# A change to a kernel

A Trainium2 kernel in raw Bass. Each change is traced through the code before it is run; then its result is given, and at the end why.

## The inputs

From the reference program:

~~~python
D_MODEL = 1024
BATCH = 1
SEQ = 512
DEPTH = 2
DEC_BATCH = 1
DEC_SEQ = 32
PAST_LEN = 256
CHUNK = 64
N_A_LAYERS = DEPTH // 2
N_B_LAYERS = DEPTH - N_A_LAYERS
CONV_CH = D_MODEL
CONV_WIDTH = 31
N_HEADS = 16
QK_NOPE = 64
QK_ROPE = 32
V_HEAD = 64
KV_LORA = 256
Q_LORA = 512
ROPE_THETA = 10000.0
QBLOCK = 128
NORM_EPS = 1e-6
ATTN_SCALE = 1.0 / math.sqrt(QK_NOPE + QK_ROPE)
kernel_name = 'yoco_conformer_conv_mla_stream_step'
_drawn_inputs = setup_inputs
def setup_inputs(seed: int = 0) -> dict:
    key = jax.random.key(seed)
    ks = jax.random.split(key, 24)
    f32 = jnp.float32
    nrm = lambda k, shape, fan: jax.random.normal(k, shape, f32) * (fan ** -0.5)
    gain = lambda k, shape: 1.0 + 0.05 * jax.random.normal(k, shape, f32)
    small = lambda k, shape: 0.02 * jax.random.normal(k, shape, f32)
    return {
        'x_prompt': jax.random.normal(ks[0], (BATCH, SEQ, D_MODEL), f32),
        'x_sample': jax.random.normal(ks[1], (DEC_BATCH, DEC_SEQ, D_MODEL), f32),
        'state_conv': jax.random.normal(ks[2], (N_A_LAYERS, DEC_BATCH, CONV_WIDTH - 1, CONV_CH), f32),
        'cache_kv_latent': jax.random.normal(ks[3], (DEC_BATCH, PAST_LEN, KV_LORA), f32),
        'cache_k_rope': jax.random.normal(ks[4], (DEC_BATCH, PAST_LEN, QK_ROPE), f32),
        'g_pre': gain(ks[5], (DEPTH, D_MODEL)),
        'g_post': gain(ks[6], (DEPTH, D_MODEL)),
        'w_a_in': nrm(ks[7], (N_A_LAYERS, D_MODEL, 3 * CONV_CH), D_MODEL),
        'w_a_dw': nrm(ks[8], (N_A_LAYERS, CONV_WIDTH, CONV_CH), CONV_WIDTH),
        'b_a_dw': small(ks[9], (N_A_LAYERS, CONV_CH)),
        'g_a_ln': gain(ks[10], (N_A_LAYERS, CONV_CH)),
        'b_a_ln': small(ks[11], (N_A_LAYERS, CONV_CH)),
        'w_a_out': nrm(ks[12], (N_A_LAYERS, CONV_CH, D_MODEL), CONV_CH),
        'g_kv_in': gain(ks[13], (D_MODEL,)),
        'w_kv_a': nrm(ks[14], (D_MODEL, KV_LORA + QK_ROPE), D_MODEL),
        'g_kv_a': gain(ks[15], (KV_LORA,)),
        'w_kv_b': nrm(ks[16], (KV_LORA, N_HEADS * (QK_NOPE + V_HEAD)), KV_LORA),
        'w_b_in': nrm(ks[17], (N_B_LAYERS, D_MODEL, Q_LORA + N_HEADS * V_HEAD), D_MODEL),
        'g_q_a': gain(ks[18], (N_B_LAYERS, Q_LORA)),
        'w_q_b': nrm(ks[19], (N_B_LAYERS, Q_LORA, N_HEADS * (QK_NOPE + QK_ROPE)), Q_LORA),
        'w_b_out': nrm(ks[20], (N_B_LAYERS, N_HEADS * V_HEAD, D_MODEL), N_HEADS * V_HEAD),
    }
def setup_inputs(seed=0):
    import zlib
    import numpy as np
    out = dict(_drawn_inputs(seed))
    spreads = {}
    factors = {}
    for name, (base, spread) in spreads.items():
        noise = np.random.default_rng([zlib.crc32(name.encode()), seed]).standard_normal(out[name].shape)
        drawn = base * np.exp(spread * noise) if base else spread * noise
        out[name] = __import__('jax').numpy.asarray(drawn.astype(out[name].dtype))
    for name, factor in factors.items():
        out[name] = (out[name] * factor).astype(out[name].dtype)
    return out
~~~

## The kernel

This version passes the check below. Parts that the changes do not touch are left out, as marked.

~~~python
from contextlib import ExitStack
import concourse.bass as bass
from concourse import mybir
F32 = mybir.dt.float32
F32R = mybir.dt.float32r
BF16 = mybir.dt.bfloat16
ALU = mybir.AluOpType
ACT = mybir.ActivationFunctionType
AX_X = mybir.AxisListType.X
P = 128
D = 1024
KD = D // P
SEQ, DEC, PAST = 512, 32, 256
T = SEQ + DEC
HB = T // 2
NB = 2
# ... lines 17 to 20 left out
HEADS, NOPE, ROPE, VH = 16, 64, 32, 64
# ... lines 22 to 25 left out
WIDTH = 31
HIST = WIDTH - 1
VCOLS = HIST + SEQ + HIST + DEC
CCOLS = VCOLS - HIST
CHUNK = 64
EPS = 1e-6
SCALE = 1.0 / float(NOPE + ROPE) ** 0.5
NEG = -1e30
MROWS = SEQ // P
# ... lines 35 to 40 stand in the diff
def tap_split(j):
# ... lines 42 to 48 stand in the diff
U_AO = U_IN + 8 * KD
# ... lines 50 to 52 left out
U_G = U_Z + 2 * KD
# ... lines 54 to 61 stand in the diff
AO_AFTER = (4, 6, 8, 9, 10)
# ... lines 63 to 66 left out
ZTASK = TASKS3.index(("z", 0, 0))
# ... lines 68 to 74 stand in the diff
    eng = {"rope": "dve", "nope": "act", "k": ("act", "dve")[half], "v": ("dve", "act")[m % 2]}[kind]
# ... lines 76 to 80 left out
QTASKS = max(i for i, t in enumerate(GTASKS) if t[0] in ("rope", "nope")) + 1
# ... lines 82 to 122 left out
V_DW = 32
V_BDW = V_DW + 8 * WIDTH
V_GLN, V_BLN, V_KVIN = V_BDW + 8, V_BDW + 16, V_BDW + 24
# ... lines 126 to 142 left out
def build(nc, x_t, state_t, ckv_t, ckr_t, w_in, w_ao, w_kv, w_bi, w_qb, w_kb, w_bo, vecs_d, cc_d, ss_d, krs_d,
          y_out, conv_out, c_out, kr_out):
    ctx = ExitStack()
    with ctx:
        def sem(name):
            return ctx.enter_context(nc.semaphore(name))
        def keep(name, shape, dt=F32, side="left"):
            return ctx.enter_context(nc.sbuf_tensor(name, shape, dt, side=side))
# ... lines 151 to 153 left out
        xT = keep("xT", [P, KD, T])
        zs = keep("zs", [P, KD, T])
        rlow_hi = keep("rlow_hi", [P, 8, 512], F32R)
        rlow_lo = keep("rlow_lo", [P, 8, 512], F32R)
        stage = keep("stage", [P, STAGES, 512])
        cc = keep("cc", [P, T])
        ss = keep("ss", [P, T])
        kr = keep("kr", [P, KEYS])
# ... lines 162 to 167 stand in the diff
        negmax = keep("negmax", [P, 2, 2])
        rowmax = keep("rowmax", [P, 2, 2])
        rowsum = keep("rowsum", [P, 2, 2])
        rinv = keep("rinv", [P, 2, 2])
        sq = keep("sq", [P, 4, HB], F32, "right")
# ... lines 173 to 175 left out
        right, (y, v, sig, prod, part, ysums, state) = region(
            "right", ("y", [P, KD, T], F32), ("v", [P, 2, VCOLS], F32), ("sig", [P, T], F32),
            ("prod", [P, PRODS, CCOLS], F32), ("part", [P, 2, CCOLS], F32),
            ("ysums", [P, 2, T], F32), ("state", [P, KD, HIST], F32))
# ... lines 180 to 196 left out
        right, (fsq,) = region("right", ("fsq", [P, NB, 6, HB], F32))
# ... lines 198 to 204 left out
        eye = mean_b[:, 0:P]
        ps = ctx.enter_context(nc.psum_tensor("ps", [P, 8, 512], F32))
# ... lines 207 to 210 left out
        cache_in, c_stored = sem("cache_in"), sem("c_stored")
        stage_in = [sem(f"stage_in{i}") for i in range(STAGES)]
        conv_out_done, rope_moved, krows_in, outs_done = (
            sem("conv_out_done"), sem("rope_moved"), sem("krows_in"), sem("outs_done"))
        hi_done = sem("hi_done")
        xsq_done, uhi_done = sem("xsq_done"), sem("uhi_done")
        sqrt_done = sem("sqrt_done")
        sig_done, z_evac, prod_done, ysq_done, gate_done = (
# ... lines 219 to 230 stand in the diff
        tap_done, y_ready = sem("tap_done"), sem("y_ready")
        ln_norm, yz_full = sem("ln_norm"), sem("yz_full")
        h_done, xn_full, xn_lo_dve = sem("h_done"), sem("xn_full"), sem("xn_lo_dve")
        xsum_done, xsum1_done = sem("xsum_done"), sem("xsum1_done")
        osum_done, hsum_done, qsum_done, fsum_done = sem("osum_done"), sem("hsum_done"), sem("qsum_done"), sem("fsum_done")
        kr_done, c_full, qn_full = sem("kr_done"), sem("c_full"), sem("qn_full")
        g_evac_dve, rope_done, max_done, prob_done, pt_evac_dve, att_done = (
            sem("g_evac_dve"), sem("rope_done"), sem("max_done"), sem("prob_done"), sem("pt_evac_dve"), sem("att_done"))
        oo_lo, y_done = sem("oo_lo"), sem("y_done")
        pool_self, y_done_pool = sem("pool_self"), sem("y_done_pool")
# ... lines 241 to 248 stand in the diff
            sem("scores_done"), sem("pt_done"), sem("pv_done"), sem("f_done"), sem("fstat_done"))
        def blk(b):
            return slice(b * HB, (b + 1) * HB)
# ... lines 252 to 256 left out
            return ps[:, 2 * q + b, 512 - HB:512] if b == 0 else ps[:, 2 * q + b, 0:HB]
# ... lines 258 to 263 stand in the diff
            n = unit_cols(u)
# ... lines 265 to 331 left out
        def _(sp):
# ... lines 333 to 376 left out
            for g in range(NG):
# ... lines 378 to 383 left out
                if g:
                    first = U_G + GU * (g + 1)
# ... lines 386 to 399 left out
        def _(act):
            def load_table(func):
                nc.scalar.activation(warm[:], ones[0:1, 0:1], func)
            act.wait_ge(const_set, 1)
            load_table(ACT.Sqrt)
            def xsquare(n):
# ... lines 406 to 422 stand in the diff
            hi(act, 3)
            for n in range(2 * KD):
                b, k = divmod(n, KD)
                act.wait_ge(u_full, n + 1)
                nc.scalar.activation(act_hi[:, k, blk(b)], ps[:, 6 + n % 2, 0:HB], ACT.Copy).then_inc(uhi_done, 1)
                if n < 4:
# ... lines 429 to 436 stand in the diff
                if j >= 2:
                    act.wait_ge(fold_done, folds(max(1, j - 2)))
                nc.scalar.activation(sq[:, 2 * (j % 2):2 * (j % 2) + 2, :], two(y[:, j, :]), ACT.Square).then_inc(ysq_done, 1)
            def tap_product(j, i):
# ... lines 441 to 446 left out
                nc.scalar.activation(prod[:, i % PRODS, :], v[:, j % 2, w:w + CCOLS], ACT.Copy,
                                     scale=vecs[:, V_DW + WIDTH * j + w:V_DW + WIDTH * j + w + 1]).then_inc(prod_done, 1)
# ... lines 449 to 507 left out
            load_table(ACT.Sqrt)
            for i in range(4, KD - 1):
                hi(act, U_AO + i)
            act.wait_ge(fold_done, folds(KD - 3))
# ... lines 512 to 524 stand in the diff
                nc.scalar.activation(y[:, m, blk(b)], ps[:, n % 4, 0:HB], ACT.Square).then_inc(osq_done, 1)
                nc.scalar.activation(zs[:, m, blk(b)], ps[:, n % 4, 0:HB], ACT.Copy).then_inc(o_evac, 1)
            def split_yz(n):
                b, k = divmod(n, KD)
# ... lines 529 to 536 stand in the diff
            load_table(ACT.Silu)
            hi(act, U_AO + KD + AO_EARLY - 1)
            for n in range(2 * KD):
                b, k = divmod(n, KD)
                act.wait_ge(ln_norm, n + 1)
                if n >= 2:
                    act.wait_ge(yz_full, n - 1)
                nc.scalar.activation(silu_out(n), y[:, k, blk(b)], ACT.Silu, bias=vecs[:, V_BLN + k:V_BLN + k + 1],
                                     scale=vecs[:, V_GLN + k:V_GLN + k + 1]).then_inc(ln_silu, 1)
# ... lines 546 to 563 left out
            def evac_p(p):
                kind, m, b = TASKS3[p]
                src = ps[:, p % 4, 0:HB]
# ... lines 567 to 572 left out
                elif m < KL:
                    nc.scalar.activation(y[:, m, blk(b)], src, ACT.Square).then_inc(psq_done, 1)
                    nc.scalar.activation(cf[:, m, blk(b)], src, ACT.Copy).then_inc(p_evac, 1)
                else:
                    if b:
                        act.wait_ge(kr_done, 1)
                    nc.scalar.activation(kr_ps[:], ps[0:2 * ROPE, p % 4, 0:HB], ACT.Copy).then_inc(p_evac, 1)
# ... lines 580 to 593 stand in the diff
            evac_o(13)
# ... lines 595 to 597 left out
            evac_o(14)
# ... lines 599 to 605 stand in the diff
            evac_p(1)
# ... lines 607 to 611 left out
            for i in range(KD + 4, 2 * KD - 1):
# ... lines 613 to 619 stand in the diff
            evac_p(5)
# ... lines 621 to 623 left out
            for k in range(KL):
                nc.scalar.activation(c_hi[:, k, T:KEYS], cf[:, k, T:KEYS], ACT.Copy).then_inc(c_hi_done, 1)
# ... lines 626 to 706 left out
            def evac_f(n):
# ... lines 708 to 711 left out
                nc.scalar.activation(fsq[:, b, m if m < 6 else m - 4, :], ps[:, f_bank(n), 0:HB], ACT.Square).then_inc(fsq_done, 1)
                if n < F_EVACS:
                    nc.scalar.activation(zs[:, m, blk(b)], ps[:, f_bank(n), 0:HB], ACT.Copy,
                                         scale=vecs[:, V_POST1 + m:V_POST1 + m + 1]).then_inc(f_evac, 1)
            act.wait_ge(att_done, NITEM)
            for n in range(len(O_LATE)):
# ... lines 718 to 728 stand in the diff
            def link(ins):
                self_count[0] += 1
                ins.then_inc(dve_self, 1)
# ... lines 732 to 761 stand in the diff
                nc.vector.tensor_tensor(act_lo[:, k, blk(b)], ps[:, 6 + n % 2, 0:HB], act_hi[:, k, blk(b)].bitcast(F32),
                                        ALU.subtract).then_inc(u_lo, 1)
# ... lines 764 to 774 stand in the diff
                                               scalar=vecs[:, V_PRE0 + k:V_PRE0 + k + 1],
                                               in1=stat(N_IN + b), op0=ALU.mult, op1=ALU.mult).then_inc(u_full, 1)
# ... lines 777 to 794 left out
            for j in range(KD):
# ... lines 796 to 801 left out
                for w in range(taps):
# ... lines 803 to 807 left out
                    if w == 0:
                        ins = nc.vector.tensor_scalar(dst, src, tap, vecs[:, V_BDW + j:V_BDW + j + 1], ALU.mult, ALU.add)
                    elif w == 1:
                        ins = nc.vector.tensor_scalar(dst, src, tap, None, ALU.mult)
                    else:
                        dve.wait_ge(tap_done, taps_issued - 1)
                        ins = nc.vector.scalar_tensor_tensor(out=dst, in0=src, scalar=tap, in1=dst,
# ... lines 815 to 826 left out
                ins = finish(outs, acc[0], rest)
                if last:
                    ins.then_inc(tap_done, 1)
# ... lines 830 to 832 left out
                    nc.vector.tensor_tensor(y[:, j, 0:SEQ], outs[0], ps[:, 0, 0:SEQ], ALU.add)
# ... lines 834 to 850 stand in the diff
                dve.wait_ge(gate_done, k + 1)
# ... lines 852 to 869 stand in the diff
                def scale(m):
                    dve.wait_ge(evacuated, count)
                    if m >= 3:
                        dve.wait_ge(done, KD * b + m - 2)
                    return link(nc.vector.scalar_tensor_tensor(
                        out=ps[:, RES_BANKS[b][m % 3], 0:HB], in0=zs[:, m, blk(b)], scalar=vecs[:, gain + m:gain + m + 1],
                        in1=stat(N_O[b]), op0=ALU.mult, op1=ALU.mult))
# ... lines 877 to 884 left out
            def rotate_keys(b):
# ... lines 886 to 888 left out
                dst = kr[2 * ROPE:3 * ROPE, blk(b)]
# ... lines 890 to 907 left out
            for i in range(1, 4):
# ... lines 909 to 916 stand in the diff
# ... lines 917 to 922 left out
# ... lines 923 to 933 stand in the diff
# ... lines 934 to 959 left out
# ... lines 960 to 966 stand in the diff
            variance(N_Q, pair(6), QL)
            for k in range(KL):
# ... lines 969 to 975 stand in the diff
                nc.vector.scalar_tensor_tensor(out=qa[:, k, :], in0=qa[:, k, :], scalar=vecs[:, V_QA + k:V_QA + k + 1],
                                               in1=rstd_b[:], op0=ALU.mult, op1=ALU.mult).then_inc(qn_full, 1)
            def gevac(n):
# ... lines 979 to 982 left out
                bank = task_bank(n)
                dve.wait_ge(g_done, n + 1)
                if kind == "rope":
                    src = ps[:, bank, 0:HB]
# ... lines 987 to 992 left out
                    at = link(nc.vector.tensor_tensor(rope_a[64:128, 1, :], src[0:64], ss[0:64, blk(half)], ALU.mult))
# ... lines 994 to 1068 left out
            for n, (b, k) in enumerate(O_LATE):
# ... lines 1070 to 1072 left out
            for b, more, count in ((0, 2, 4), (1, 2, 8), (0, 4, 10), (0, 2, 12)):
# ... lines 1074 to 1088 stand in the diff
                            op0=ALU.mult, op1=ALU.mult))
# ... lines 1090 to 1092 left out
                    return out, link(nc.vector.tensor_tensor(out, zs[:, m, blk(b)], rstd, ALU.mult))
                following = scale(0)
                for i, m in enumerate(tiles):
                    part_of, at = following
# ... lines 1097 to 1101 left out
        def _(pool):
# ... lines 1103 to 1231 left out
            nc.gpsimd.memset(ident[:], 0.0).then_inc(pool_set, 1)
            pool.wait_ge(pool_set, 3)
            nc.gpsimd.affine_select(out=ident[:], in_=ident[:], compare_op=ALU.not_equal, fill=1.0, base=0,
                                    pattern=[[-1, P]], channel_multiplier=1).then_inc(pool_set, 1)
            for u in range(U_G + KD, UNITS):
                for k in O_EARLY_AT.get({U_BO + 4: 30, U_BO + 5: 31}.get(u), ()):
# ... lines 1238 to 1244 stand in the diff
                for i, m in enumerate(tiles):
                    nc.gpsimd.tensor_tensor(zs[:, m, blk(b)], zs[:, m, blk(b)], rstd_b[:, blk(b)],
                                            ALU.mult).then_inc(pool_self, 1)
                    if i:
                        before = tiles[i - 1]
                        pool.wait_ge(pool_self, base + i)
                        nc.gpsimd.tensor_tensor(xT[:, before, blk(b)], xT[:, before, blk(b)], zs[:, before, blk(b)],
                                                ALU.add).then_inc(y_done_pool, 1)
                pool.wait_ge(pool_self, base + len(tiles))
                nc.gpsimd.tensor_tensor(xT[:, tiles[-1], blk(b)], xT[:, tiles[-1], blk(b)], zs[:, tiles[-1], blk(b)],
# ... lines 1255 to 1269 stand in the diff
                pe.wait_ge(diag_done, PE_TAPS)
                for i in range(PE_TAPS):
                    w = LAST_DVE_TAPS + i
                    first, last = i == 0, i == PE_TAPS - 1
                    nc.tensor.matmul(ps[:, 0, 0:SEQ], diags[i], v[:, (KD - 1) % 2, w:w + SEQ], start=first, stop=last)
                    ins = nc.tensor.matmul(ps[:, 1, 0:DEC], diags[i], v[:, (KD - 1) % 2, w + SEQ + HIST:w + CCOLS],
                                           start=first, stop=last)
                ins.then_inc(ptap_done, 1)
            for j in range(KD):
                if j == 0:
                    for b in range(NB):
                        for k in range(KD):
                            if b == 0:
# ... lines 1283 to 1288 stand in the diff
                                           act_lo[:, k, blk(b)], k == 0, k == KD - 1)
                                if b and k == KD - 1:
                                    last.then_inc(mt_done, 1)
                for i in range(2 if j == 0 else 0, 3):
# ... lines 1293 to 1301 left out
                    for k in range(KD):
# ... lines 1303 to 1305 left out
                        for b in range(NB):
# ... lines 1307 to 1325 stand in the diff
                        ready(pe, units + k)
                    if fresh is not None:
# ... lines 1328 to 1335 stand in the diff
                    last = nc.tensor.matmul(ps[:, bank, 0:HB], ones[:], src[:, i, :], start=i == 0, stop=i == tiles - 1)
# ... lines 1337 to 1348 stand in the diff
                    if k == KD - 1:
                        last.then_inc(o_done, 1)
            for n in range(O_FIRST, 2 * KD):
                b, m = divmod(n, KD)
                if n >= 4:
                    pe.wait_ge(o_evac, n - 3)
# ... lines 1355 to 1361 stand in the diff
                    last = square_sums(4 + b, y[:, 0:KL, blk(b)], KL)
                last.then_inc(pstat_done, 1)
            def qstat():
                pe.wait_ge(qsum_done, 2)
                for b in range(NB):
                    last = square_sums(6 + b, y[:, KL:KL + 2, blk(b)])
                last.then_inc(pstat_done, 1)
            for p, (kind, m, b) in enumerate(TASKS3):
# ... lines 1370 to 1374 left out
                if kind == "kv" and m == KL:
# ... lines 1376 to 1378 left out
                    last.then_inc(p_done, 1)
# ... lines 1380 to 1386 stand in the diff
                if n:
                    pe.wait_ge(g_evac_act, evacs("act", n - 1))
                    pe.wait_ge(g_evac_dve, evacs("dve", n - 1))
            def gtask(n):
                g, i = divmod(n, NTASK)
                kind, m, half, _ = GTASKS[i]
                bank = task_bank(n)
# ... lines 1394 to 1494 left out
                last.then_inc(pv_done, 1)
# ... lines 1496 to 1501 stand in the diff
                               o_lo[:, k, blk(b)], k == 0, k == KD - 1)
# ... lines 1503 to 1511 left out
            for i in range(STEPS):
# ... lines 1513 to 1523 left out
                for n in tasks[1:]:
# ... lines 1525 to 1540 stand in the diff
                for n in range(2, 4):
# ... lines 1542 to 1549 left out
            for n in range(4, 2 * KD):
# ... lines 1551 to 1556 left out
                fproduct(n, range(KD)).then_inc(f_done, 1)
# ... lines 1558 to 1563 stand in the diff
    import numpy as np
# ... lines 1565 to 1570 left out
    def columns(a):
# ... lines 1572 to 1619 left out
~~~

## The check

Each version is built for the chip and then run in the instruction-level simulator with its race detector on. The run must end, and the outputs must be finite and agree with the reference within bounds. A version can fail by a data race, a semaphore race, a deadlock, NaN or inf, wrong values, a read of memory that it has not written, or a refusal by the build. The simulator fills memory that was never written with NaN and refuses most reads of bytes that still belong to an earlier tile.

## Change 1, to the kernel above

~~~diff
--- before.py
+++ after.py
@@ -35,6 +35,9 @@
 QK = NOPE + ROPE + MROWS
 STAGES = 5
 RING = 16
+TOKENS = ((0, 91), (91, 91), (182, 90))
+ROWS = TOKENS[0][1]
+SELS = 2 * len(TOKENS)
 POOL_TAPS = 7
 PADDS = POOL_TAPS - 1
 LAST_DVE_TAPS, PE_TAPS = 10, 13
@@ -42,7 +45,8 @@
     return (LAST_DVE_TAPS, LAST_DVE_TAPS + PE_TAPS) if j == KD - 1 else (WIDTH - POOL_TAPS, WIDTH - POOL_TAPS)
 PRODS = 4
 GLU_AHEAD = (0, 3, 6, 6, 6, 6, 15)
-YMEAN, YSQ = (7, 4), (0, 1)
+YSUMS = (7, 5)
+YMEAN = (4, 7)
 def folds(j):
     return 2 * j
 U_IN = 0
@@ -54,8 +58,8 @@
 GU = KQ + KL
 U_BO = U_G + NG * GU
 UNITS = U_BO + 2 * KD
-FINAL_DVE, FINAL_POOL = ((0, 1, 2, 3), (4, 5, 6, 7, 3)), ((4, 5, 6, 7), (0, 1, 2))
-Y_ORDER = ((0, 4, 1, 5, 2, 3, 6, 7), (4, 0, 5, 6, 1, 7, 3, 2))
+FINAL_DVE, FINAL_POOL = ((0, 1, 2, 3), (3, 4, 5, 6, 7)), ((4, 5, 6, 7), (0, 1, 2))
+Y_ORDER = ((0, 4, 1, 5, 2, 3, 6, 7), (3, 0, 4, 5, 1, 6, 7, 2))
 F_EVACS = 12
 FSTAT_SLOTS = {13: (0, 1, 4), 14: (5,), 15: (2,)}
 AO_EARLY = 3
@@ -68,7 +72,7 @@
 C_AT, Q_AT = 4, 6
 RES_BANKS = ((6, 7, 5), (6, 7, 4))
 LN_RSTD = 5
-SILU_BANKS = ((6, 3), (6, 7))
+SILU_BANKS = ((6, 3), (6, 4))
 O_FIRST = 3
 N_IN, N_LN, N_O, N_H, N_KV, N_Q, N_F = 0, 2, (4, 6), (5, 7), 8, 9, 10
 def group_task(kind, m, half=0):
@@ -162,6 +166,11 @@
         vecs = keep("vecs", [P, NVEC])
         ones = keep("ones", [P, P])
         warm = keep("warm", [1, 1])
+        sel = keep("sel", [P, 2 * SELS - 1])
+        tmean = keep("tmean", [P, NB, len(TOKENS)])
+        tsquare = keep("tsquare", [P, NB, len(TOKENS)])
+        tvar = keep("tvar", [P, N_F + NB, len(TOKENS)])
+        trstd = keep("trstd", [P, N_F + NB, len(TOKENS)])
         mean_b = keep("mean_b", [P, T])
         rstd_b = keep("rstd_b", [P, T])
         var_b = keep("var_b", [P, T])
@@ -219,12 +228,13 @@
             sem("sig_done"), sem("z_evac"), sem("prod_done"), sem("ysq_done"), sem("gate_done"))
         state_put, fold_done = sem("state_put"), sem("fold_done")
         diag_done = sem("diag_done")
-        ln_silu, yz_hi, msq_done = sem("ln_silu"), sem("yz_hi"), sem("msq_done")
+        ln_silu, yz_hi = sem("ln_silu"), sem("yz_hi")
         o_evac, osq_done, hsq_done, xn_hi = sem("o_evac"), sem("osq_done"), sem("hsq_done"), sem("xn_hi")
         p_evac, psq_done, c_hi_done, qn_hi_done = sem("p_evac"), sem("psq_done"), sem("c_hi_done"), sem("qn_hi_done")
         g_evac_act, exp_done, pt_evac_act = sem("g_evac_act"), sem("exp_done"), sem("pt_evac_act")
         oe_hi, oe_lo = sem("oe_hi"), sem("oe_lo")
         oo_hi, f_evac, fsq_done = sem("oo_hi"), sem("f_evac"), sem("fsq_done")
+        rstd_copied = sem("rstd_copied")
         const_set, dve_self, var_done, rstd_done = sem("const_set"), sem("dve_self"), sem("var_done"), sem("rstd_done")
         scaled = sem("scaled")
         u_full, u_lo = sem("u_full"), sem("u_lo")
@@ -241,8 +251,10 @@
         mask_set = sem("mask_set")
         pool_set, lo_done, v_done, padd_done = sem("pool_set"), sem("lo_done"), sem("v_done"), sem("padd_done")
         yz_lo, xn_lo, c_lo_done, qn_lo_done = sem("yz_lo"), sem("xn_lo"), sem("c_lo_done"), sem("qn_lo_done")
-        xstat_done, mt_done, ystat_done, ymean_done, o_done, ostat_done, hstat_done = (
-            sem("xstat_done"), sem("mt_done"), sem("ystat_done"), sem("ymean_done"), sem("o_done"), sem("ostat_done"), sem("hstat_done"))
+        xstat_done, mt_done, ystat_done, o_done, ostat_done, hstat_done = (
+            sem("xstat_done"), sem("mt_done"), sem("ystat_done"), sem("o_done"), sem("ostat_done"), sem("hstat_done"))
+        tmean_done, xrstd_put, ymean_put, yrstd_put, orstd_put, hrstd_put, frstd_put = (
+            sem("tmean_done"), sem("xrstd_put"), sem("ymean_put"), sem("yrstd_put"), sem("orstd_put"), sem("hrstd_put"), sem("frstd_put"))
         ptap_done = sem("ptap_done")
         p_done, pstat_done, g_done = sem("p_done"), sem("pstat_done"), sem("g_done")
         scores_done, pt_done, pv_done, f_done, fstat_done = (
@@ -258,6 +270,10 @@
         def silu_out(n):
             b, k = divmod(n, KD)
             return ps[:, SILU_BANKS[b][k % 2], 0:HB]
+        def one_at(c, n):
+            return sel[:, SELS - 1 - c:SELS - 1 - c + n]
+        def ymean(b):
+            return ps[:, YMEAN[b], 0:HB]
         def two(ap):
             return ap.rearrange("p (b t) -> p b t", b=NB)
         def slot(u):
@@ -406,17 +422,19 @@
                 b, i = divmod(n, KD // 2)
                 act.wait_ge(x_in[n // 2], 16)
                 nc.scalar.activation(y[:, 2 * i:2 * i + 2, blk(b)], xT[:, 2 * i:2 * i + 2, blk(b)], ACT.Square).then_inc(xsq_done, 1)
-            def sqrt_of(n, b=None):
-                s = slice(0, T) if b is None else blk(b)
+            def sqrt_of(n):
                 act.wait_ge(var_done, n + 1)
-                nc.scalar.activation(var_b[:, s], var_b[:, s], ACT.Sqrt).then_inc(sqrt_done, 1)
+                nc.scalar.activation(var_b[:], var_b[:], ACT.Sqrt).then_inc(sqrt_done, 1)
+            def token_sqrt(n):
+                act.wait_ge(var_done, n + 1)
+                nc.scalar.activation(tvar[0:ROWS, n, :], tvar[0:ROWS, n, :], ACT.Sqrt).then_inc(sqrt_done, 1)
             for n in range(4):
                 xsquare(n)
             hi(act, 0)
             hi(act, 1)
             xsquare(4)
             xsquare(5)
-            sqrt_of(N_IN, 0)
+            token_sqrt(N_IN)
             xsquare(6)
             xsquare(7)
             hi(act, 2)
@@ -429,8 +447,8 @@
                     hi(act, 4 + n)
                 if n >= KD:
                     hi(act, n)
-                if n == 6:
-                    sqrt_of(N_IN + 1, 1)
+                if n == 5:
+                    token_sqrt(N_IN + 1)
                     load_table(ACT.Sigmoid)
             def ysquare(j):
                 act.wait_ge(y_ready, j + 1)
@@ -512,13 +530,8 @@
             act.wait_ge(y_ready, KD)
             for b in range(NB):
                 nc.scalar.activation(sq[:, 2 + b, :], y[:, KD - 1, blk(b)], ACT.Square).then_inc(ysq_done, 1)
-            def mean_square(b):
-                act.wait_ge(ymean_done, b + 1)
-                nc.scalar.activation(rstd_b[:, blk(b)], ps[:, YMEAN[b], 0:HB], ACT.Square, scale=1.0 / D).then_inc(msq_done, 1)
-            mean_square(0)
             hi(act, U_AO + KD - 1)
             evac_z(KD - 1)
-            mean_square(1)
             def evac_o(n):
                 b, m = divmod(n, KD)
                 act.wait_ge(o_done, n + 1)
@@ -529,8 +542,7 @@
                 act.wait_ge(yz_full, n + 1)
                 nc.scalar.activation(act_hi[:, k, blk(b)], y[:, k, blk(b)], ACT.Copy).then_inc(yz_hi, 1)
             for b in range(NB):
-                act.wait_ge(var_done, N_LN + b + 1)
-                nc.scalar.activation(var_b[:, blk(b)], ps[:, YSQ[b], 0:HB], ACT.Sqrt).then_inc(sqrt_done, 1)
+                token_sqrt(N_LN + b)
                 if b == 0:
                     for i in range(AO_EARLY - 1):
                         hi(act, U_AO + KD + i)
@@ -580,14 +592,14 @@
             load_table(ACT.Sqrt)
             for n in range(4, 8):
                 evac_o(n)
-            sqrt_of(N_O[0], 0)
+            token_sqrt(N_O[0])
             for n, tiles in ((8, ()), (9, (0, 1, 2)), (10, (3, 4, 5, 6)), (11, (7,))):
                 evac_o(n)
                 for i in tiles:
                     hsquare(i)
             for u in range(U_KV, U_KV + 5):
                 hi(act, u)
-            sqrt_of(N_H[0], 0)
+            token_sqrt(N_H[0])
             evac_o(12)
             for u in range(U_KV + 5, U_KV + 7):
                 hi(act, u)
@@ -599,7 +611,7 @@
             evac_o(15)
             for u in range(U_Q, U_Q + 4):
                 hi(act, u)
-            sqrt_of(N_O[1], 1)
+            token_sqrt(N_O[1])
             evac_p(0)
             for u in range(U_Q + 4, U_Q + 6):
                 hi(act, u)
@@ -613,7 +625,7 @@
                 hsquare(i)
             evac_p(3)
             hsquare(2 * KD - 1)
-            sqrt_of(N_H[1], 1)
+            token_sqrt(N_H[1])
             evac_p(4)
             for i in range(KD, KD + 4):
                 xn_split(i)
@@ -718,11 +730,17 @@
                 oo_split(n)
             for i in range(KD):
                 hi(act, U_BO + KD + i)
+            def rstd_copy(b):
+                act.wait_ge(frstd_put, b + 1)
+                nc.scalar.activation(rstd_b[:, blk(b)], ps[:, 4 + b, 0:HB], ACT.Copy).then_inc(rstd_copied, 1)
             for n in range(2 * KD):
                 evac_f(n)
                 if n == 12:
-                    sqrt_of(N_F, 0)
-            sqrt_of(N_F + 1, 1)
+                    token_sqrt(N_F)
+                if n == 13:
+                    rstd_copy(0)
+            token_sqrt(N_F + 1)
+            rstd_copy(1)
         @block.vector
         def _(dve):
             self_count = [0]
@@ -732,30 +750,36 @@
                 return self_count[0]
             nc.vector.memset(v[:, :, 0:HIST], 0.0)
             nc.vector.memset(ones[:], 1.0).then_inc(const_set, 1)
+            nc.vector.memset(sel[:], 0.0).then_inc(const_set, 1)
+            dve.wait_ge(const_set, 2)
+            nc.vector.memset(sel[:, SELS - 1:SELS], 1.0).then_inc(const_set, 1)
             def fold(sums, more, got, count, done, after=0):
                 dve.wait_ge(got, count)
                 if after:
                     dve.wait_ge(done, after)
                 nc.vector.tensor_tensor(sums, sums, more, ALU.add).then_inc(done, 1)
-            def variance(n, src, count, b=None):
-                s = slice(0, T) if b is None else blk(b)
-                dst = var_b[:, s] if b is not None else two(var_b[:])
-                nc.vector.tensor_scalar(dst, src, 1.0 / count, EPS, ALU.mult, ALU.add).then_inc(var_done, 1)
+            def variance(n, src, count):
+                nc.vector.tensor_scalar(two(var_b[:]), src, 1.0 / count, EPS, ALU.mult, ALU.add).then_inc(var_done, 1)
+            def token_variance(n, bank):
+                nc.vector.tensor_scalar(tvar[0:ROWS, n, :], ps[0:ROWS, bank, 0:len(TOKENS)], 1.0 / D, EPS,
+                                        ALU.mult, ALU.add).then_inc(var_done, 1)
             def stat(n):
                 bank = {N_IN: 4, N_IN + 1: 5, N_LN: LN_RSTD, N_LN + 1: LN_RSTD, N_O[0]: 4, N_O[1]: 5,
                         N_H[0]: 4, N_H[1]: 5}[n]
                 return ps[:, bank, 0:HB]
-            def inverse(n, dst=None, b=None):
-                s = slice(0, T) if b is None else blk(b)
+            def inverse(n):
                 dve.wait_ge(sqrt_done, n + 1)
-                nc.vector.reciprocal(dst[:, s] if dst is not None else stat(n), var_b[:, s]).then_inc(rstd_done, 1)
+                nc.vector.reciprocal(rstd_b[:], var_b[:]).then_inc(rstd_done, 1)
                 dve.wait_ge(rstd_done, n + 1)
+            def token_inverse(n):
+                dve.wait_ge(sqrt_done, n + 1)
+                nc.vector.reciprocal(trstd[0:ROWS, n, :], tvar[0:ROWS, n, :]).then_inc(rstd_done, 1)
             for i in range(1, 4):
                 fold(y[:, 0:2, blk(0)], y[:, 2 * i:2 * i + 2, blk(0)], xsq_done, i + 1, xsum_done, i - 1 if i > 1 else 0)
             fold(y[:, 0, blk(0)], y[:, 1, blk(0)], xsq_done, 4, xsum_done, 3)
             dve.wait_ge(xstat_done, 1)
-            variance(N_IN, ps[:, 4, 0:HB], D, 0)
-            inverse(N_IN, None, 0)
+            token_variance(N_IN, 4)
+            token_inverse(N_IN)
             def u_split(n):
                 b, k = divmod(n, KD)
                 dve.wait_ge(uhi_done, n + 1)
@@ -764,11 +788,13 @@
             dve.wait_ge(vecs_in, 16)
             for n in range(2 * KD):
                 b, k = divmod(n, KD)
-                if n == 5:
+                if n == 4:
                     dve.wait_ge(xstat_done, 2)
-                    variance(N_IN + 1, ps[:, 5, 0:HB], D, 1)
-                if n == KD:
-                    inverse(N_IN + 1, None, 1)
+                    token_variance(N_IN + 1, 5)
+                if n == 6:
+                    token_inverse(N_IN + 1)
+                if k == 0:
+                    dve.wait_ge(xrstd_put, b + 1)
                 if n >= 2:
                     dve.wait_ge(u_lo, n - 1)
                 nc.vector.scalar_tensor_tensor(out=ps[:, 6 + n % 2, 0:HB], in0=xT[:, k, blk(b)],
@@ -834,17 +860,22 @@
                     ins = nc.vector.tensor_tensor(y[:, j, SEQ:T], outs[1], ps[:, 1, 0:DEC], ALU.add)
                 ins.then_inc(y_ready, 1)
             def moments(b):
-                sums = ps[:, YSQ[b], 0:HB]
-                dve.wait_ge(msq_done, b + 1)
+                w = len(TOKENS)
+                sums, squares = ps[0:ROWS, YSUMS[b], 0:w], ps[0:ROWS, YSUMS[b], w:2 * w]
+                mean, square, var = tmean[0:ROWS, b, :], tsquare[0:ROWS, b, :], tvar[0:ROWS, N_LN + b, :]
                 dve.wait_ge(ystat_done, b + 1)
-                n = link(nc.vector.scalar_tensor_tensor(out=sums, in0=sums, scalar=1.0 / D, in1=rstd_b[:, blk(b)],
+                nc.vector.tensor_scalar(mean, sums, -1.0 / D, None, ALU.mult).then_inc(tmean_done, 1)
+                dve.wait_ge(tmean_done, b + 1)
+                n = link(nc.vector.tensor_tensor(square, mean, mean, ALU.mult))
+                dve.wait_ge(dve_self, n)
+                n = link(nc.vector.scalar_tensor_tensor(out=var, in0=squares, scalar=1.0 / D, in1=square,
                                                         op0=ALU.mult, op1=ALU.subtract))
                 dve.wait_ge(dve_self, n)
-                nc.vector.tensor_scalar(sums, sums, 0.0, EPS, ALU.max, ALU.add).then_inc(var_done, 1)
+                nc.vector.tensor_scalar(var, var, 0.0, EPS, ALU.max, ALU.add).then_inc(var_done, 1)
             def centre(n):
                 b, k = divmod(n, KD)
-                return link(nc.vector.scalar_tensor_tensor(out=y[:, k, blk(b)], in0=ps[:, YMEAN[b], 0:HB], scalar=-1.0 / D,
-                                                           in1=y[:, k, blk(b)], op0=ALU.mult, op1=ALU.add))
+                dve.wait_ge(ymean_put, b + 1)
+                return link(nc.vector.tensor_tensor(y[:, k, blk(b)], ymean(b), y[:, k, blk(b)], ALU.add))
             def gate(n):
                 b, k = divmod(n, KD)
                 dve.wait_ge(ln_silu, n + 1)
@@ -852,18 +883,21 @@
                 nc.vector.tensor_tensor(y[:, k, blk(b)], silu_out(n), zs[:, k, blk(b)], ALU.mult).then_inc(yz_full, 1)
             moments(0)
             moments(1)
-            inverse(N_LN, None, 0)
+            token_inverse(N_LN)
             centred = centre(0)
             for n in range(2 * KD):
                 b, k = divmod(n, KD)
                 following = centre(n + 1) if n + 1 < 2 * KD else 0
+                if n == 0:
+                    token_inverse(N_LN + 1)
                 if n == KD:
-                    dve.wait_ge(ln_norm, KD)
-                    inverse(N_LN + 1, None, 1)
+                    gate(n - 1)
+                if k == 0:
+                    dve.wait_ge(yrstd_put, b + 1)
                 dve.wait_ge(dve_self, centred)
                 nc.vector.tensor_tensor(y[:, k, blk(b)], y[:, k, blk(b)], stat(N_LN + b), ALU.mult).then_inc(ln_norm, 1)
                 centred = following
-                if n >= 1:
+                if n >= 1 and n != KD:
                     gate(n - 1)
             gate(2 * KD - 1)
             def residual(b, gain, evacuated, count, done, between=None):
@@ -909,8 +943,9 @@
                 ofold(0, i)
             for b in range(NB):
                 dve.wait_ge(ostat_done, b + 1)
-                variance(N_O[b], ps[:, 4 + b, 0:HB], D, b)
-                inverse(N_O[b], None, b)
+                token_variance(N_O[b], 4 + b)
+                token_inverse(N_O[b])
+                dve.wait_ge(orstd_put, b + 1)
                 def between(m, b=b):
                     if m == 5:
                         hfold(b, 1)
@@ -923,11 +958,13 @@
                 if b == 0:
                     ofold(1, 1)
                 dve.wait_ge(hstat_done, b + 1)
-                variance(N_H[b], ps[:, 6 + b, 0:HB], D, b)
+                token_variance(N_H[b], 6 + b)
                 if b == 0:
                     scale_unit(dve, U_KV + 5)
+                token_inverse(N_H[b])
+                if b == 0:
                     scale_unit(dve, U_KV + 6)
-                inverse(N_H[b], None, b)
+                dve.wait_ge(hrstd_put, b + 1)
                 dve.wait_ge(h_done, KD * (b + 1))
                 for m in range(KD):
                     nc.vector.tensor_tensor(zs[:, m, blk(b)], stat(N_H[b]), xT[:, m, blk(b)], ALU.mult).then_inc(xn_full, 1)
@@ -960,7 +997,7 @@
             dve.wait_ge(kr_done, 2)
             dve.wait_ge(pstat_done, 1)
             variance(N_KV, pair(4), LORA)
-            inverse(N_KV, rstd_b)
+            inverse(N_KV)
             for u in range(U_Z + KD + 4, U_Z + KD + 5):
                 scale_unit(dve, u)
             dve.wait_ge(pstat_done, 2)
@@ -969,7 +1006,7 @@
                 nc.vector.scalar_tensor_tensor(out=cf[:, k, 0:T], in0=cf[:, k, 0:T], scalar=vecs[:, V_KVA + k:V_KVA + k + 1],
                                                in1=rstd_b[:], op0=ALU.mult, op1=ALU.mult).then_inc(c_full, 1)
             dve.wait_ge(c_full, KL)
-            inverse(N_Q, rstd_b)
+            inverse(N_Q)
             for u in range(U_Z + KD + 5, U_G):
                 scale_unit(dve, u)
             for k in range(KQ):
@@ -1074,15 +1111,18 @@
                 fold(fsq[:, b, 0:2, :], fsq[:, b, more:more + 2, :], fsq_done, count, fsum_done, {10: 1, 12: 3}.get(count, 0))
             for b in range(NB):
                 dve.wait_ge(fstat_done, b + 1)
-                variance(N_F + b, ps[:, 4 + b, 0:HB], D, b)
-                inverse(N_F + b, rstd_b, b)
+                token_variance(N_F + b, 4 + b)
+                token_inverse(N_F + b)
+                dve.wait_ge(frstd_put, b + 1)
                 dve.wait_ge(f_evac, F_EVACS)
                 tiles = FINAL_DVE[b]
                 def scale(i, b=b, tiles=tiles):
                     m = tiles[i]
-                    rstd = rstd_b[:, blk(b)]
+                    rstd = ps[:, 4 + b, 0:HB]
                     if b and m >= 4:
+                        rstd = rstd_b[:, blk(b)]
                         dve.wait_ge(fsq_done, 2 * KD)
+                        dve.wait_ge(rstd_copied, b + 1)
                         out = ps[:, m - 4, 0:HB]
                         return out, link(nc.vector.scalar_tensor_tensor(
                             out=out, in0=out, scalar=vecs[:, V_POST1 + m:V_POST1 + m + 1], in1=rstd,
@@ -1238,7 +1278,7 @@
                     rest(zs[:, k, blk(0)], o_hi[:, k, blk(0)], o_lo[:, k, blk(0)], k + 1, oe_lo, oe_hi)
                 lo(pool, u)
             for b in range(NB):
-                pool.wait_ge(rstd_done, N_F + b + 1)
+                pool.wait_ge(rstd_copied, b + 1)
                 pool.wait_ge(f_evac, F_EVACS)
                 tiles = FINAL_POOL[b]
                 base = len(FINAL_POOL[0]) * b
@@ -1255,15 +1295,26 @@
                                         ALU.add).then_inc(y_done_pool, 1)
         @block.tensor
         def _(pe):
-            def sums(bank, src, k, done=None):
-                ins = nc.tensor.matmul(ps[:, bank, 0:HB], ones[:], src, start=k == 0, stop=k == KD - 1)
-                if done is not None:
-                    ins.then_inc(done, 1)
-            pe.wait_ge(const_set, 1)
+            def token_sums(bank, c, width, src, first, last):
+                for i, (at, n) in enumerate(TOKENS):
+                    ins = nc.tensor.matmul(ps[0:n, bank, c:c + width], src[:, at:at + n], one_at(i, width),
+                                           start=first and i == 0, stop=last and i == len(TOKENS) - 1)
+                return ins
+            def spread(dst, columns):
+                for i, (at, n) in enumerate(TOKENS):
+                    ins = nc.tensor.matmul(dst[:, at:at + n], columns[0:n, i:i + 1].to_broadcast([n, P]), eye[0:n, 0:n],
+                                           start=True, stop=True)
+                return ins
+            def rstd_spread(n, bank, done):
+                pe.wait_ge(rstd_done, n + 1)
+                spread(ps[:, bank, 0:HB], trstd[:, n, :]).then_inc(done, 1)
+            pe.wait_ge(const_set, 3)
             def xstat(b):
                 pe.wait_ge(xsum1_done if b else xsum_done, 4)
-                nc.tensor.matmul(ps[:, 4 + b, 0:HB], ones[:], y[:, 0, blk(b)], start=True, stop=True).then_inc(xstat_done, 1)
+                token_sums(4 + b, 0, len(TOKENS), y[:, 0, blk(b)], True, True).then_inc(xstat_done, 1)
             xstat(0)
+            pe.wait_ge(pool_set, 2)
+            rstd_spread(N_IN, 4, xrstd_put)
             def last_taps():
                 pe.wait_ge(v_done, KD)
                 pe.wait_ge(state_put, KD)
@@ -1283,6 +1334,8 @@
                                 ready(pe, k)
                                 if k == 2:
                                     xstat(1)
+                                if k == KD - 1:
+                                    rstd_spread(N_IN + 1, 5, xrstd_put)
                             pe.wait_ge(u_lo, KD * b + k + 1)
                             for t in range(2):
                                 last = mm3(half_of(t, b), cols(slot(k), P * t), act_hi[:, k, blk(b)],
@@ -1307,19 +1360,29 @@
                             last = mm3(half_of(t % 2, b), w, act_hi[:, k, blk(b)], act_lo[:, k, blk(b)],
                                        k == 0, k == KD - 1)
                     last.then_inc(mt_done, 1)
-            def ysum(out, src, first):
-                return nc.tensor.matmul(out, ones[:], src, start=first, stop=not first)
+            w = len(TOKENS)
+            def ysum(src, b, squares, first, last):
+                for i, (at, n) in enumerate(TOKENS):
+                    ins = nc.tensor.matmul(ps[0:n, YSUMS[b], 0:2 * w], src[:, at:at + n], one_at(w * squares + i, 2 * w),
+                                           start=first and i == 0, stop=last and i == w - 1)
+                return ins
+            def ysums_of(b):
+                ysum(ysums[:, 0, blk(b)], b, 0, True, False)
+                ysum(ysums[:, 1, blk(b)], b, 1, False, False)
             pe.wait_ge(fold_done, folds(KD - 2))
-            ysum(ps[:, YMEAN[0], 0:HB], ysums[:, 0, blk(0)], True)
+            ysums_of(0)
             pe.wait_ge(y_ready, KD)
+            ysum(y[:, KD - 1, blk(0)], 0, 0, False, False)
+            ysums_of(1)
             for b in range(NB):
-                mean, squares = ps[:, YMEAN[b], 0:HB], ps[:, YSQ[b], 0:HB]
                 if b:
-                    ysum(mean, ysums[:, 0, blk(b)], True)
-                ysum(mean, y[:, KD - 1, blk(b)], False).then_inc(ymean_done, 1)
-                ysum(squares, ysums[:, 1, blk(b)], True)
+                    ysum(y[:, KD - 1, blk(1)], 1, 0, False, False)
                 pe.wait_ge(ysq_done, KD + b)
-                ysum(squares, sq[:, 2 + b, :], False).then_inc(ystat_done, 1)
+                ysum(sq[:, 2 + b, :], b, 1, False, True).then_inc(ystat_done, 1)
+            for b in range(NB):
+                pe.wait_ge(tmean_done, b + 1)
+                spread(ymean(b), tmean[:, b, :]).then_inc(ymean_put, 1)
+            rstd_spread(N_LN, LN_RSTD, yrstd_put)
             def product(bank, units, m, b, kts, stats=None, fresh=None):
                 for k in kts:
                     if m == 0 and b == 0:
@@ -1328,8 +1391,8 @@
                         fresh(k)
                     last = mm3(ps[:, bank, 0:HB], cols(slot(units + k), P * m), act_hi[:, k, blk(b)],
                                act_lo[:, k, blk(b)], k == 0, k == KD - 1)
-                    if stats is not None and k == KD // 2 - 1:
-                        stats()
+                    if stats is not None and k in stats:
+                        stats[k]()
                 return last
             def square_sums(bank, src, tiles=2):
                 for i in range(tiles):
@@ -1337,12 +1400,22 @@
                 return last
             def ostat(b):
                 pe.wait_ge(osum_done, 3 * (b + 1))
-                square_sums(4 + b, y[:, 0:2, blk(b)]).then_inc(ostat_done, 1)
+                token_sums(4 + b, 0, len(TOKENS), y[:, 0, blk(b)], True, False)
+                token_sums(4 + b, 0, len(TOKENS), y[:, 1, blk(b)], False, True).then_inc(ostat_done, 1)
             def hstat(b):
                 pe.wait_ge(hsum_done, 3 * (b + 1))
-                square_sums(6 + b, y[:, 0:2, blk(b)]).then_inc(hstat_done, 1)
+                token_sums(6 + b, 0, len(TOKENS), y[:, 0, blk(b)], True, False)
+                token_sums(6 + b, 0, len(TOKENS), y[:, 1, blk(b)], False, True).then_inc(hstat_done, 1)
+            def ospread(b):
+                rstd_spread(N_O[b], 4 + b, orstd_put)
+            def hspread(b):
+                rstd_spread(N_H[b], 4 + b, hrstd_put)
+            MID, END = KD // 2 - 1, KD - 1
             pe.wait_ge(z_evac, KD)
             for k in range(KD):
+                if k == KD - 2:
+                    pe.wait_ge(ln_norm, KD)
+                    rstd_spread(N_LN + 1, LN_RSTD, yrstd_put)
                 pe.wait_ge(yz_lo, k + 1)
                 for m in range(O_FIRST):
                     last = product(m, U_AO, m, 0, [k])
@@ -1355,7 +1428,8 @@
                 if n == KD:
                     pe.wait_ge(yz_lo, 2 * KD)
                 product(n % 4, U_AO + 8 * (m // 4), m % 4, b, range(KD),
-                        {KD: lambda: ostat(0), KD + 4: lambda: hstat(0)}.get(n)).then_inc(o_done, 1)
+                        {KD: {MID: lambda: ostat(0), END: lambda: ospread(0)},
+                         KD + 4: {MID: lambda: hstat(0), END: lambda: hspread(0)}}.get(n)).then_inc(o_done, 1)
             def cstat():
                 pe.wait_ge(psq_done, 2 * KL + KQ)
                 for b in range(NB):
@@ -1380,7 +1454,8 @@
                     continue
                 def xn_ready(k, b=b):
                     pe.wait_ge(xn_lo_dve if k % 2 else xn_lo, KD // 2 * b + k // 2 + 1)
-                stats = {0: lambda: ostat(1), 4: lambda: hstat(1), 10: lambda: cstat(), ZTASK: lambda: qstat()}.get(p)
+                stats = {0: {MID: lambda: ostat(1), END: lambda: ospread(1)}, 4: {MID: lambda: hstat(1), END: lambda: hspread(1)},
+                         10: {MID: cstat}, ZTASK: {MID: qstat}}.get(p)
                 product(p % 4, units, col, b, range(KD), stats,
                         xn_ready if (kind, m) == ("kv", 0) else None).then_inc(p_done, 1)
             def wait_evacs(n):
@@ -1496,6 +1571,8 @@
             def fproduct(n, kts):
                 m, b = FTASKS[n]
                 for k in kts:
+                    if n == 13 and k == KD // 2:
+                        rstd_spread(N_F, 4, frstd_put)
                     if n in FSTAT_SLOTS and k == KD // 2:
                         fstat1(FSTAT_SLOTS[n])
                     last = mm3(ps[:, f_bank(n), 0:HB], cols(slot(U_BO + 8 * (m // 4) + k), P * (m % 4)), o_hi[:, k, blk(b)],
@@ -1525,16 +1602,15 @@
                     gtask(n)
             def fstat0():
                 pe.wait_ge(fsum_done, 4)
-                for i in range(2):
-                    last = nc.tensor.matmul(ps[:, 4, 0:HB], ones[:], fsq[:, 0, i, :], start=i == 0, stop=i == 1)
-                last.then_inc(fstat_done, 1)
+                token_sums(4, 0, len(TOKENS), fsq[:, 0, 0, :], True, False)
+                token_sums(4, 0, len(TOKENS), fsq[:, 0, 1, :], False, True).then_inc(fstat_done, 1)
             def fstat1(slots, last=False):
                 for i in slots:
                     if i < 2:
                         pe.wait_ge(fsum_done, 2)
                     else:
                         pe.wait_ge(fsq_done, {4: 13, 5: 14, 2: 15, 3: 16}[i])
-                    ins = nc.tensor.matmul(ps[:, 5, 0:HB], ones[:], fsq[:, 1, i, :], start=i == 0, stop=last)
+                    ins = token_sums(5, 0, len(TOKENS), fsq[:, 1, i, :], i == 0, last)
                 return ins
             pe.wait_ge(att_done, NITEM - 1)
             for k in range(O_EARLY):
@@ -1558,6 +1634,7 @@
                 if n == 12:
                     fstat0()
             fstat1((3,), True).then_inc(fstat_done, 1)
+            rstd_spread(N_F + 1, 5, frstd_put)
 def kernel(x_prompt, x_sample, state_conv, cache_kv_latent, cache_k_rope,
            g_pre, g_post, w_a_in, w_a_dw, b_a_dw, g_a_ln, b_a_ln, w_a_out,
            g_kv_in, w_kv_a, g_kv_a, w_kv_b, w_b_in, g_q_a, w_q_b, w_b_out):
~~~

### Trace

1. Hunks in order.
- Constants: `TOKENS`, `ROWS`=91, `SELS`=6; `YSUMS`=(7,5), `YMEAN`=(4,7); `FINAL_DVE`, `Y_ORDER`; `SILU_BANKS` b=1 odd becomes bank 4.
- Buffers `sel`, `tmean`, `tsquare`, `tvar`, `trstd`. Semaphores `rstd_copied`, `tmean_done` and the `*_put` ones; `msq_done` and `ymean_done` go.
- Helpers `one_at`, `ymean`.
- ACT: `token_sqrt`, `mean_square` removed, `rstd_copy`.
- DVE: `sel` memsets, `token_variance`, `token_inverse`, new `moments`/`centre`, `gate(7)` moved, waits on the put semaphores, final scale from PSUM.
- Pool: waits on `rstd_copied`.
- PE: `token_sums`, `spread`, `ysum`, MID/END hooks, final spreads.

2. Shapes. HB = 544/2 = 272 = 91+91+90. `sel` has 11 columns with 1.0 in column 5. `one_at(0,6)` is columns 5:11 and `one_at(5,6)` is 0:6, both in range, with the one at position c. A token-sum matmul gives [n, width] with the sum in column i and zeros elsewhere. The start matmul covers 91 rows, so every row later read has been written. Row 90 of column 2 holds 0 and becomes EPS, then sqrt, then 1000: finite, and `columns[0:n]` with n=90 never uses it.

3. Accumulation. Is a bit cleared in mid-group? `ysums_of(0)` starts bank 7 once, and `ysums_of(1)` starts bank 5 once. Other starts go to other banks until the sums have been read. In `spread`, three starts in one bank clear only bits; each piece is a complete product, so its data stays. The last matmul of a group has 90 rows and carries `stop`; `last_mm` has no observable effect on hardware by the Trainium skill's PSUM page.

4. Constants and `eye`. PE waits `const_set` 3, the third DVE memset. `eye` is `mean_b[:, 0:P]`. The later `ident` memset precedes a wait for `pool_set` 3, so counts 1 and 2 come earlier, matching `pe.wait_ge(pool_set, 2)`. The lines writing `eye` are left out. No printed line writes `mean_b` later.

5. Input norm, possible cycle. PE issues xstat(0), then waits `rstd_done` 1. DVE token_variance(0), ACT `token_sqrt(N_IN)` and `token_inverse` need nothing further from PE. For b=1, DVE n=4 waits `xstat_done` 2; PE issues it at k=2 after `u_lo` 2, already given. ACT does `token_sqrt(1)` at n=5 after `u_full` 6; DVE inverts at n=6, after issuing `u_full` 6. DVE n=8 waits `xrstd_put` 2; PE issues that at k=7, before its wait for `u_lo` 8, needing only `u_lo` 7. No cycle, given that the left-out `u_split` calls trail by one.

6. Was bank 5 free for `ysums_of(1)`? The old mean for b=1 went to bank 4 behind the same wait for `y_ready`. `half_of` puts b=0 and b=1 of one q in banks 2q and 2q+1; its q is 0 or 1, so it leaves 4 and 5 alone. The old sums also used 7, 0 and 1 before the last z evacuation, leaving banks 2 and 3 for z. The z bank itself is not printed.

7. LayerNorm values. mean = -sums/D, square = mean², var = squares/D - square, clamped, plus EPS. `centre` adds the negative mean to y. Signs agree. Each dependent DVE pair has a `tmean_done` or `dve_self` wait.

8. LayerNorm banks. `spread(ymean(1))` overwrites bank 7, which moments(0) read. It waits `tmean_done` 2, issued after the `dve_self` wait on that read. `rstd_spread(N_LN, 5)` waits `rstd_done` 3, issued after moments(1) finished with bank 5. Silu n=9 writes bank 4, last read by centre(7); it waits `ln_norm` 10, far later. Silu n=8 uses bank 6.

9. Second LN spread. PE at k=6 has passed `yz_lo` 6, then waits `ln_norm` 8. DVE n=7 gives norm 8 and gate(6). At n=8 DVE issues centre(9) and gate(7), then waits `yrstd_put` 2. Neither needs PE past k=6. Bank 5 is overwritten only after norm(7) completed. DVE n=0 now waits `sqrt_done` 4, behind two ACT `hi` calls. ACT performs these, and a third, before any silu, so they cannot need a gate.

10. Output norm, b=0. At n=8 END, PE waits `rstd_done` 5. ACT has `token_sqrt(4)` straight after `evac_o(7)`, needing `o_done` 8. At n=12 END it waits `rstd_done` 6. ACT runs evac_o(8..11), the squares and hi up to U_KV+4, then the sqrt, before `evac_o(12)`. Ring unit U_KV+4 replaces U_AO+4, last used at n=11. DVE moved `token_inverse` ahead of `scale_unit(U_KV + 6)`, so that unit's staging cannot block it.

11. Output norm, b=1. At p=0 END PE waits `rstd_done` 7; `token_sqrt(N_O[1])` sits before `evac_p(0)`, and hi U_Q+3 replaces U_AO+11, if the left-out constants follow that order. At p=4 END the sqrt sits after `evac_p(3)`, before `evac_p(4)`. Acyclic. The spreads hit banks 4 and 5 after DVE's sums reads; RES_BANKS (6,7,5) and (6,7,4) avoid the live statistic.

12. Final norm. `fstat0` follows product 12. At product 13, k=4, PE waits `rstd_done` 11; ACT's sqrt follows `evac_f(12)`, which needs `f_done` 13. For b=1 the last sum waits `fsq_done` 16, then the spread writes bank 5. Final tile coverage: b=0 DVE 0-3 and Pool 4-7, b=1 DVE 3-7 and Pool 0-2. `Y_ORDER` keeps each engine's order.

13. Who else reads banks 4 and 5 at the end? `rstd_copy(b)` (ACT) and DVE's `scale` both wait `frstd_put` b+1 and both read `ps[:, 4 + b, 0:HB]`; nothing orders them. For b=1 tile 3 is first and reads bank 5 as ACT copies it. Bytes cannot change, as both only read. On silicon the Trainium skill's PSUM page says even two reads from different engines in one bank and quadrant collide. Whether the simulator's detector counts read against read is not shown. As a memory race it has no writer. Writes to `rstd_b` are ordered by `rstd_copied` for Pool and for DVE m>=4.

14. Operand legality. `centre`, `moments`, `residual` and `scale` each take at most one tensor from PSUM; tiles m>=4 use the SBUF copy. The stationary operand with step 0 keeps its partitions in dim 0. All are fp32. New space is about 400 bytes per partition.

15. Weighing. Dependencies, counts and values close wherever they are printed. The riskiest new access is the unordered ACT and DVE read pair of banks 4 and 5. Its data is fixed by `frstd_put`, which both await, so results hold; a detector that flags shared-bank reads would give a race. The forecast is a pass, with a data race as the runner-up.

Verdict before the run: it passes the check (chance of passing: 64 in 100).

### Result

The version failed with a data race.

~~~text
PsumBankConflict: PSUM bank conflict (core 0): Activation READ(ps) and the earlier DVE READ(ps) both use PSUM bank 4, partitions 0-31, and nothing orders them: the earlier instruction is DVE instruction #829 and engine Activation is only synchronized with DVE instructions through #823.
Prior Instruction I-3645 : DVE TensorTensor wait:S[y_done]>=2 out=[dt.float32@ps_set+3584:[[4096, 128], [1, 272]]] in=[dt.float32@zs_set+1632:[[4352, 128], [1, 272]], dt.float32@ps_set+2048:[[4096, 128], [1, 272]]] op=AluOpType.mult  update:S[dve_self]++1
Current Instruction I-1937 : ACT Activation wait:S[frstd_put]>=1 out=[dt.float32@rstd_b_set:[[544, 128], [1, 272]]] in=[dt.float32@ps_set+2048:[[4096, 128], [1, 272]], 0, 1, 0] func=ActivationFunctionType.Copy  update:S[rstd_copied]++1
~~~

## Trying a fix

Step 13 found this. The `ACT.Copy` of `rstd_copy(0)` and DVE #829, the first `scale`, read bank 4, partitions 0-31; Activation knows DVE only through #823. A repair must cover both banks' pairs. Waiting for `rstd_copied` in DVE's `b` loop does so and keeps the PSUM operand.

~~~diff
--- before.py
+++ after.py
@@ -1114,5 +1114,5 @@
                 token_variance(N_F + b, 4 + b)
                 token_inverse(N_F + b)
-                dve.wait_ge(frstd_put, b + 1)
+                dve.wait_ge(rstd_copied, b + 1)
                 dve.wait_ge(f_evac, F_EVACS)
                 tiles = FINAL_DVE[b]
~~~

Every DVE read of the spread now follows ACT's copy, which itself followed `frstd_put`, so PE's write stays ordered too. The wait covers banks 4 and 5 alike. New risk is a cycle: ACT reaches `rstd_copy(0)` only after `evac_f(13)`, but the needed folds and `token_inverse` precede DVE's wait, and nothing printed makes product 13 need a later DVE step. The left-out lines of `evac_f` and a hidden later conflict remain; a pass is likely. Chance of passing: 88 in 100.

The patched version passed the check.

The pass confirms that the wait for `rstd_copied` orders both bank pairs; it was not run on a chip. It cures the fault; DVE's first scales of block 0 now also come after `evac_f(13)`, which ACT performs before the copy. The inner `dve.wait_ge(rstd_copied, b + 1)` is now redundant. The cause's "DVE #829, the first `scale`" is false: offset 1632 = 3 × 544 is tile 3, the fourth of `FINAL_DVE[0]`. `evac_f` was partly left out.

## Why change 1 failed

The PSUM page of the Trainium skill decides the case: two engines may not be unordered on one bank and quadrant, reads against reads included. Before the change DVE's reciprocal wrote `rstd_b` and the final scale read it from SBUF, so bank 4 had no second reader. A chip is exposed: ScalarE read with VectorE read raises `PSUM_COLLISION` and mostly returns wrong data. Whether these two overlap in time was not run.

The trace in hindsight. Step 13 found the exact pair and the missing order, then discounted it: "Bytes cannot change, as both only read" and "As a memory race it has no writer". The first is no defence, because the page it cites says colliding readers mostly get wrong data. The second asks for a writer, while the run counts a `PsumBankConflict` between two reads as a data race. Whether the checker counts two reads was left as unknown, although the page's rule is about accesses by two engines, not about writers.

Step 15 then named the pair the riskiest access and closed it with `frstd_put`. That wait orders both readers after PE's write and neither after the other. Step 4 has a slip without effect: `const_set` 3 comes from the fourth DVE memset, since the memset of `v` does not increment it.

Step 13 worked its example on block 1, bank 5. Block 0 is met first, and there `scale` never waits for `rstd_copied`. In the patched version one wait ahead of `scale` orders both blocks.

To carry over. When a change makes a statistic in PSUM readable by two engines, look for a semaphore that orders one reader after the other, since a shared wait on the producer orders neither. Treat two unordered reads of one bank and quadrant by ScalarE and VectorE as a conflict.
